# A change to a kernel

A Trainium2 kernel in raw Bass. Each change is traced through the code before it is run; then its result is given, and at the end why.

## The inputs

From the reference program:

~~~python
D_MODEL = 1024
BATCH = 1
SEQ = 1024
DEPTH = 1
DEC_BATCH = 8
DEC_SEQ = 1
PAST_LEN = 1024
PAGE_SIZE = 128
N_META = 16
BLOCK = 128
FOX_HEADS = 8
FOX_DH = 64
FOX_W = FOX_HEADS * FOX_DH
GLA_HEADS = 4
GLA_DK = 64
GLA_DV = 128
GLA_K = GLA_HEADS * GLA_DK
GLA_V = GLA_HEADS * GLA_DV
GLA_RANK = 16
GLA_TAU = 16.0
D_FF = ((-(-8 * D_MODEL // 3) + 255) // 256) * 256
LN_EPS = 1e-5
NORM_EPS = 1e-6
NEG_INF = -1e30
ALPHA = (2.0 * DEPTH) ** 0.25
BETA = (8.0 * DEPTH) ** -0.25
IN_SPLITS = (FOX_W, FOX_W, FOX_W, FOX_HEADS, GLA_K, GLA_K, GLA_V, GLA_V, GLA_RANK, D_MODEL, D_MODEL)
N_IN = sum(IN_SPLITS)
kernel_name = 'fox_gla_hybrid_step'
_drawn_inputs = setup_inputs
def setup_inputs(seed: int = 0) -> dict:
    key = jax.random.key(seed)
    ks = jax.random.split(key, 24)
    n_pages = PAST_LEN // PAGE_SIZE
    n_used = DEC_BATCH * n_pages
    n_pool = n_used + max(1, n_used // 4)
    nrm = lambda k, shape, s: jax.random.normal(k, shape, jnp.float32) * s
    page_table = jax.random.permutation(ks[5], n_pool)[:n_used].reshape(DEC_BATCH, n_pages).astype(jnp.int32)
    return {
        'x_prompt': nrm(ks[0], (BATCH, SEQ, D_MODEL), 1.0),
        'x_sample': nrm(ks[1], (DEC_BATCH, DEC_SEQ, D_MODEL), 1.0),
        'cache_k': nrm(ks[2], (DEPTH, n_pool, PAGE_SIZE, FOX_HEADS, FOX_DH), 1.0),
        'cache_v': nrm(ks[3], (DEPTH, n_pool, PAGE_SIZE, FOX_HEADS, FOX_DH), 1.0),
        'cache_lf': jax.nn.log_sigmoid(nrm(ks[4], (DEPTH, n_pool, PAGE_SIZE, FOX_HEADS), 1.0)),
        'state_gla': nrm(ks[6], (DEPTH, DEC_BATCH, GLA_HEADS, GLA_DK, GLA_DV), 1.0),
        'page_table': page_table,
        'meta': nrm(ks[7], (N_META, D_MODEL), 1.0),
        'w_in': nrm(ks[8], (DEPTH, D_MODEL, N_IN), D_MODEL ** -0.5),
        'b_f': nrm(ks[9], (DEPTH, FOX_HEADS), 0.1),
        'w_a2': nrm(ks[10], (DEPTH, GLA_RANK, GLA_K), GLA_RANK ** -0.5),
        'b_a': nrm(ks[11], (DEPTH, GLA_K), 0.1),
        'gla_norm_g': 1.0 + nrm(ks[12], (DEPTH, GLA_DV), 0.1),
        'w_pa': nrm(ks[13], (DEPTH, FOX_W, D_MODEL), FOX_W ** -0.5),
        'w_pb': nrm(ks[14], (DEPTH, GLA_V, D_MODEL), GLA_V ** -0.5),
        'w_o': nrm(ks[15], (DEPTH, D_MODEL, D_MODEL), D_MODEL ** -0.5 * BETA),
        'ln1_g': 1.0 + nrm(ks[16], (DEPTH, D_MODEL), 0.1),
        'ln1_b': nrm(ks[17], (DEPTH, D_MODEL), 0.05),
        'w_gate': nrm(ks[18], (DEPTH, D_MODEL, D_FF), D_MODEL ** -0.5),
        'w_up': nrm(ks[19], (DEPTH, D_MODEL, D_FF), D_MODEL ** -0.5),
        'w_down': nrm(ks[20], (DEPTH, D_FF, D_MODEL), D_FF ** -0.5 * BETA),
        'ln2_g': 1.0 + nrm(ks[21], (DEPTH, D_MODEL), 0.1),
        'ln2_b': nrm(ks[22], (DEPTH, D_MODEL), 0.05),
    }
def setup_inputs(seed=0):
    import zlib
    import numpy as np
    out = dict(_drawn_inputs(seed))
    spreads = {}
    factors = {'gla_norm_g': 3.72}
    for name, (base, spread) in spreads.items():
        noise = np.random.default_rng([zlib.crc32(name.encode()), seed]).standard_normal(out[name].shape)
        drawn = base * np.exp(spread * noise) if base else spread * noise
        out[name] = jnp.asarray(drawn.astype(out[name].dtype))
    for name, factor in factors.items():
        out[name] = (out[name] * factor).astype(out[name].dtype)
    return out
~~~

## The kernel

This version passes the check below. Parts that the changes do not touch are left out, as marked.

~~~python
from contextlib import ExitStack
import numpy as np
import concourse.bass as bass
from concourse import mybir
F32 = mybir.dt.float32
F32R = mybir.dt.float32r
BF16 = mybir.dt.bfloat16
I32 = mybir.dt.int32
ALU = mybir.AluOpType
ACT = mybir.ActivationFunctionType
AX = mybir.AxisListType.X
P = 128
D = 1024
KT = D // P
META, SEQ, NB = 16, 1024, 8
TP = META + SEQ
T = TP + NB
NT = 9
TAIL = TP - 8 * P
CHUNKS = [(0, 352), (352, 352), (704, 344)]
FH, DH = 8, 64
FW = FH * DH
GH, GDK, GDV = 4, 64, 128
GK, GV = GH * GDK, GH * GDV
RANK = 16
TAU = 16.0
DFF = 2816
PAGE, NPAGE = 128, 8
NPOOL = 80
ALPHA = 2.0 ** 0.25
NEG = -1e30
O_FA = 3 * FW
O_QB = O_FA + FH
O_KB = O_QB + GK
O_VB = O_KB + GK
O_RB = O_VB + GV
O_AL = O_RB + GV
O_GA = O_AL + RANK
O_GB = O_GA + D
RING = 3
PAN_QKV = 1
PAN_GLA = PAN_QKV + 12
PAN_MERGE = PAN_GLA + 12
PAN_O = PAN_MERGE + 24
PAN_FFN = PAN_O + 8
FGROUPS = DFF // (2 * P)
PANELS = PAN_FFN + 6 * FGROUPS
ROW_ALR = 32
def width(t):
    return P if t < 8 else TAIL
SEG = 384
SEGS = -(-TP // SEG)
NI = 2 * NT
PER_SEG = SEG // P
GROUPS = 2 * SEGS
def probability_tiles():
    out = []
    for k in range(GROUPS):
        h, s = divmod(k, SEGS)
        q0, q1 = SEG * s, min(SEG * (s + 1), TP)
        n = -(-q1 // P)
        for t in range(n):
            c0 = max(q0, P * t)
            out.append((k, t, h, t, c0, q1 - c0, t == n - 1))
    return out
TILES = probability_tiles()
NTILE = len(TILES)
TILES_TO = [sum(x[0] <= k for x in TILES) for k in range(GROUPS)]
ITEM_AT = {3: [0, 1, 2], 6: [0, 2, 4], 9: [0, 3, 6]}
def group_size(k):
    return sum(x[0] == k for x in TILES)
class Banks:
    def __init__(self):
        self.n, self.at, self.per = [0] * 8, None, [0] * 8
    def loop(self, register, per):
        self.base, self.at, self.per = list(self.n), register, per
    def end(self, times):
        assert [a - b for a, b in zip(self.n, self.base)] == self.per, (self.n, self.base, self.per)
        self.n = [b + times * p for b, p in zip(self.base, self.per)]
        self.at, self.per = None, [0] * 8
    def before(self, b):
        return self.n[b] + (self.at * self.per[b] if self.at is not None and self.per[b] else 0)
    def after(self, b):
        return self.n[b] + 1 + (self.at * self.per[b] if self.at is not None and self.per[b] else 0)
    def use(self, b):
        self.n[b] += 1
XT_BANKS = [(2 * t + g) % 8 for t in range(NT) for g in range(2)]
K_TURN, V_TURN = [6, 7, 6], [7, 3, 4]
PAIR_PER = [2, 2, 2, 2, 2, 1, 2, 2]
G_LG, G_KTURN, G_VTURN = [6, 7, 6], [6, 7, 6], [[7, 6, 7], [6, 7, 6]]
G_VB, G_OS = [6, 7, 6, 7], 6
GLA_PER = [9, 4, 8, 4, 9, 8, 15, 11]
FFN_PER = [5, 5, 5, 5, 5, 5, 3, 3]
MEAN_BANKS, SQ_BANKS = [6, 7, 6], [7, 6, 7]
A3, B3 = [0, 1, 2], [3, 4, 5]
OUT_BANKS = [6, 7, 0, 1, 2, 3, 4, 5]
SILU = ACT.Silu
KV_STORES = 6
def build(nc, IN, OUT):
    es = ExitStack()
    with es:
        sems = {}
        def sem(name):
            if name not in sems:
                sems[name] = es.enter_context(nc.semaphore(name))
            return sems[name]
        bank_full = [sem(f"bank_full{b}") for b in range(8)]
        bank_free = [sem(f"bank_free{b}") for b in range(8)]
        raw_loaded = [sem(f"raw_loaded{s}") for s in range(RING)]
        psum = es.enter_context(nc.psum_tensor("psum", [P, 8, 512], F32))
        top = [-(-nc.sbuf_base // 32) * 32]
        def size(shape, dt):
            n = int(np.prod(shape[1:])) * (2 if dt == BF16 else 4)
            return -(-n // 32) * 32
        def keep(name, shape, dt=F32):
            t = nc.alloc_sbuf_tensor_at(name, shape, dt, offset=top[0])
            top[0] += size(shape, dt)
            return t
        def region(offset, limit):
            at = [offset]
            def put(name, shape, dt=F32):
                t = nc.alloc_sbuf_tensor_at(name, shape, dt, offset=at[0])
                at[0] += size(shape, dt)
                assert at[0] <= offset + limit, (name, at[0] - offset, limit)
                return t
            return put
# ... lines 127 to 130 left out
        identr = keep("identr", [P, P], F32R)
# ... lines 132 to 140 left out
        OHB = top[0]
        oh = keep("oh", [P, 8, T], F32R)
        OLB = top[0]
# ... lines 144 to 146 left out
        HALF = 4 * T * 4
        EARLY, WA = size([P, P], F32) + 3 * size([P, P], BF16), size([RANK, GK], F32)
# ... lines 149 to 154 left out
        RE = R1 + R1N - EARLY - WA
# ... lines 156 to 167 left out
        C_AFTER = R1 + size([P, T], F32) + 3 * size([NB, FW], F32) + 128 + 32
        qh, ql, kh, kl = (a(x, [P, T], F32R) for x in ("qh", "ql", "kh", "kl"))
        cb, vh, vl = b("cb", [P, 2, TP]), b("vh", [P, T], F32R), b("vl", [P, T], F32R)
        vx, k_tok = c("vx", [P, NT, 3 * DH]), c("k_tok", [P, NT, P])
        pt, of = c("pt", [P, 3, SEG]), c("of", [P, 2, SEG])
        nmT = c("nmT", [2, 2, SEG], F32R)
        nmax, nms = c("nmax", [P, NI]), c("nms", [P, NI, 2], F32R)
        negc_tok, nck = c("negc_tok", [P, NT, FH]), c("nck", [P, NT, 2])
# ... lines 176 to 211 left out
        negc_dram = nc.dram_tensor("negc_scratch", [FH, TP], F32, kind="Internal").ap()
        def bank(b):
            return psum[:, b, :]
        def wt(buf, slot, k):
            return buf[:, slot, k * P:(k + 1) * P]
        def f(ap):
            return ap.bitcast(F32)
        def apart(engine):
            engine.sem_inc(sem(f"apart_{str(engine.engine).split('.')[-1]}"), 1)
# ... lines 221 to 224 left out
            def small(dst, src):
                sp.dma_start(dst, src, allow_slow_non_contiguous=True).then_inc(sem("params_loaded"), 16)
            def halves(slot, parts):
                for dst, src in parts:
                    sp.dma_start(dst, src).then_inc(raw_loaded[slot], 16)
            def columns(slot, w, col):
                src = w.rearrange("(k p) n -> p k n", p=P)
                dst = raw[:, slot, :].rearrange("p (k n) -> p k n", n=P)
                halves(slot, [(dst[:, 4 * m:4 * m + 4, :], src[:, 4 * m:4 * m + 4, bass.ds(col, P)])
                              for m in range(2)])
            def panel_free(p):
                if isinstance(p, int) and p < RING:
                    return
                sp.wait_ge(sem("panel_split"), p - RING + 1)
                if not isinstance(p, int):
                    apart(sp)
# ... lines 241 to 270 left out
            def spread(j):
                sp.dma_start(cb[:, :, :], negc_dram[bass.ds(2 * j, 2), :].partition_broadcast(P))\
                    .then_inc(sem("cb_loaded"), 16)
# ... lines 274 to 282 left out
                sp.wait_ge(sem("scores_read"), NI * j)
# ... lines 284 to 288 left out
            def page(n, p):
                at = n * NPAGE + p
                return sp.value_load(pages[0:1, at:at + 1], min_val=0, max_val=NPOOL - 1)
            def fill(n):
                cache = IN["cache_k"][0] if n < NB else IN["cache_v"][0]
                if n >= 3:
                    sp.wait_ge(sem("kv_used"), n - 2)
                for p in range(NPAGE):
                    sp.dma_start(kv[n % 3][:, p, :],
                                 cache[bass.ds(page(n % NB, p), 1), :, :, :].rearrange("a k h d -> (a k) (h d)"))\
                        .then_inc(sem(f"kv_loaded{n % 3}"), 16)
            for n in range(2 * NB):
                fill(n)
            def state_load(i):
                for hh_ in range(2):
                    sp.dma_start(sst[64 * hh_:64 * hh_ + 64, :, :],
                                 IN["state_gla"][0][:, bass.ds(2 * i + hh_, 1), :, :]
                                 .rearrange("b h d v -> d (b h) v")).then_inc(sem("sst_loaded"), 16)
            def gla_panels(i):
                for m, col in enumerate([O_QB + P * i, O_KB + P * i, O_VB + 2 * P * i, O_VB + 2 * P * i + P,
                                         O_RB + 2 * P * i, O_RB + 2 * P * i + P]):
                    panel_free(PAN_GLA + 6 * i + m)
                    columns((1 + m) % RING, w_in, col)
# ... lines 312 to 322 left out
            def merge_panels(m):
                panel_free(PAN_MERGE + 3 * m)
                columns(1, w_in, O_GA + P * m)
                panel_free(PAN_MERGE + 3 * m + 1)
                columns(2, w_in, O_GB + P * m)
                panel_free(PAN_MERGE + 3 * m + 2)
                dst = raw[:, 0, :].rearrange("p (k n) -> p k n", n=P)
                halves(0, [(dst[:, 4 * g:4 * g + 4, :],
                            IN[name][0].rearrange("(k p) n -> p k n", p=P)[:, :, bass.ds(P * m, P)])
                           for g, name in enumerate(["w_pa", "w_pb"])])
# ... lines 333 to 348 left out
        def _(pool):
# ... lines 350 to 373 left out
            pool.wait_ge(made, 9)
            pool.tensor_copy(identr[:, :], ident[:, :]).then_inc(made, 1)
            pool.wait_ge(made, 10)
            pool.tensor_copy(onesr[:, :], ones[0:2, :]).then_inc(made, 1)
# ... lines 378 to 380 left out
            def split(s, use, p):
                pool.wait_ge(raw_loaded[s], 32 * use)
                if not (isinstance(p, int) and p < RING):
                    pool.wait_ge(sem("panel_used"), p - RING + 1)
                apart(pool)
                pool.tensor_copy(wh[:, s, :], raw[:, s, :]).then_inc(sem("panel_high"), 1)
                pool.wait_ge(sem("panel_high"), p + 1)
                pool.tensor_tensor(wl[:, s, :], raw[:, s, :], f(wh[:, s, :]), ALU.subtract)\
                    .then_inc(sem("panel_split"), 1)
# ... lines 390 to 395 left out
        def _(pe):
            B = Banks()
            mm = nc.tensor.matmul
            def take(b):
                if isinstance(B.before(b), int) and B.before(b) == 0:
                    return
                pe.wait_ge(bank_free[b], B.before(b))
            def give(b, ins):
                ins.then_inc(bank_full[b], 1)
                B.use(b)
            def settled(b):
                pe.wait_ge(bank_free[b], B.before(b))
            def job(p, slot, banks, ks, xs, release=True, before_chunk=None):
                if p is not None:
                    pe.wait_ge(sem("panel_split"), p + 1)
                for c, (c0, cw) in enumerate(CHUNKS):
                    b = banks[c]
                    take(b)
                    if before_chunk is not None:
                        before_chunk(c)
                    out = psum[:, b, 0:cw]
                    for n, k in enumerate(ks):
                        w = (wt(wh, slot, k), wt(wl, slot, k))
                        x = [h[:, xs[1][n], c0:c0 + cw] for h in xs[0]]
                        first = mm(out, w[0], x[0], start=(n == 0), stop=False)
                        if release and c == 0 and n == 0:
                            first.then_inc(sem("panel_used"), 1)
                        mm(out, w[0], x[1], start=False, stop=False)
                        last = mm(out, w[1], x[0], start=False, stop=(n == len(ks) - 1))
                    give(b, last)
            X8 = ((xh, xl), list(range(8)))
            ALL8 = list(range(8))
            pe.wait_ge(sem("ident_ready"), 1)
            for t in range(NT):
# ... lines 430 to 458 left out
            give(4, last)
            def turn(parts, banks, extra):
                def one(out, src, cols):
                    if len(src) == 1:
                        return nc.tensor.transpose(out, src[0][:, cols], ident[:, :])
                    mm(out, src[0][:, cols], identr[:, :], start=True, stop=False)
                    return mm(out, src[1][:, cols], identr[:, :], start=False, stop=True)
                for g, b in enumerate(banks):
                    take(b)
                    for t in range(4 * g, min(4 * g + 4, NT)):
                        w = width(t)
                        last = one(psum[0:w, b, (t - 4 * g) * P:(t - 4 * g + 1) * P], parts,
                                   slice(t * P, t * P + w))
                    if g == 2:
                        for m, e in enumerate(extra):
                            last = one(psum[0:NB, b, (m + 1) * P:(m + 2) * P], e, slice(TP, T))
                    give(b, last)
            with pe.Fori(0, 4) as j:
                B.loop(j, PAIR_PER)
                p = PAN_QKV + 3 * j
                job(p, 1, A3, ALL8, X8)
                job(p + 1, 2, B3, ALL8, X8)
                job(p + 2, 0, A3, ALL8, X8)
                def scores(n):
                    h, i = divmod(n, NT)
                    nq, nk = width(i), min(P * (i + 1), TP)
                    rows = slice(DH * h, DH * h + DH)
                    if n > 0:
                        pe.wait_ge(sem("scores_read"), NI * j + n)
                        if nq < P:
                            apart(pe)
                    for c0 in range(0, nk, 512):
                        c1 = min(c0 + 512, nk)
                        last = mm(psum[0:nq, c0 // 512, 0:c1 - c0], qh[rows, i * P:i * P + nq],
                                  kh[rows, c0:c1], start=True, stop=(c1 != nk))
                    d0 = i * P - c0
                    last = mm(psum[0:nq, c0 // 512, d0:d0 + nq], identb[0:nq, 0:nq], later[0:nq, 0:nq],
                              start=False, stop=True)
                    last.then_inc(sem("scores_full"), 1)
                def group_scores(k):
                    for n in range(PER_SEG * k, PER_SEG * k + PER_SEG):
                        scores(n)
                def rows_of(k):
                    if k > 0:
                        pe.wait_ge(sem("rows_ready"), GROUPS * j + k)
                    pe.wait_ge(sem("max_split"), GROUPS * j + k + 1)
                    for q in range(PER_SEG):
                        n = PER_SEG * k + q
                        nq = width(n % NT)
                        if nq < P:
                            apart(pe)
                        last = mm(psum[0:2, 7, q * P:q * P + nq], nms[0:nq, n, :], identr[0:nq, 0:nq],
                                  start=True, stop=True)
                    last.then_inc(sem("rows_full"), 1)
                def tile_scores(x):
                    k, l, h, t, c0, n, _ = TILES[x]
                    rows, w, b = slice(DH * h, DH * h + DH), width(t), 3 + x % 2
                    if x >= 2:
                        pe.wait_ge(sem("probs_ready"), NTILE * j + x - 1)
                    if l == 0:
                        pe.wait_ge(sem("rows_ready"), GROUPS * j + k + 1)
                    if w < P:
                        apart(pe)
                    out, off = psum[0:w, b, 0:n], c0 % SEG
                    keys, queries = slice(P * t, P * t + w), slice(c0, c0 + n)
                    mm(out, kh[rows, keys], qh[rows, queries], start=True, stop=False)
                    mm(out, kh[rows, keys], ql[rows, queries], start=False, stop=False)
                    mm(out, kl[rows, keys], qh[rows, queries], start=False, stop=False)
                    diagonal = c0 == P * t
                    last = mm(out, onesr[:, 0:w], nmT[:, k % 2, off:off + n], start=False, stop=not diagonal)
                    if diagonal:
                        m = min(P, n)
                        last = mm(psum[0:w, b, 0:m], identb[0:w, 0:w], early[0:w, 0:m], start=False,
                                  stop=True)
                    last.then_inc(sem("tile_full"), 1)
                def mix(x):
                    k, l, h, t, c0, n, end = TILES[x]
                    w, b, off = width(t), 5 + k % 2, c0 % SEG
                    if l == 0 and k >= 2:
                        pe.wait_ge(sem("o_read"), GROUPS * j + k - 1)
                    pe.wait_ge(sem("probs_ready"), NTILE * j + x + 1)
                    if w < P:
                        apart(pe)
                    last = mm(psum[:, b, off:off + n], vx[0:w, t, DH * h:DH * h + P], pt[0:w, x % 3, 0:n],
                              start=(t == 0), stop=end)
                    last.then_inc(sem("mixed_in"), 1)
                for b in B3:
                    settled(b)
                turn((kh, kl), K_TURN, [(kh, kl), (qh, ql)])
                for b in A3:
                    settled(b)
                group_scores(0)
                turn((vh, vl), V_TURN, [(vh, vl)])
                group_scores(1)
                for b in range(8):
                    settled(b)
                rows_of(0)
                for x in range(NTILE):
                    k, l = TILES[x][0:2]
                    tile_scores(x)
                    if k + 2 < GROUPS and l in ITEM_AT[group_size(k)]:
                        scores(PER_SEG * (k + 2) + ITEM_AT[group_size(k)].index(l))
                    if k + 1 < GROUPS and l == 1:
                        rows_of(k + 1)
                    if x > 0:
                        mix(x - 1)
                mix(NTILE - 1)
                pe.wait_ge(sem("o_read"), GROUPS * j + GROUPS)
                B.end(4)
            for n in range(NB):
                b = n % 2
                take(b)
                settled(6)
# ... lines 572 to 582 left out
            pe.wait_ge(sem("lf_loaded"), 16 * NB * NPAGE)
# ... lines 584 to 601 left out
            take(7)
            def sample_values(n):
                f_, b = NB + n, n % 2
                pe.wait_ge(sem(f"kv_loaded{f_ % 3}"), 16 * NPAGE * (f_ // 3 + 1))
                take(b)
                for p in range(NPAGE):
                    last = mm(psum[0:FH, b, :], ss[:, n, p, :], kv[f_ % 3][:, p, :], start=(p == 0),
                              stop=(p == NPAGE - 1))
                give(b, last)
            def sample_outputs(n):
                settled(n % 2)
                for m in range(4):
                    last = mm(psum[:, 7, m * NB + n:m * NB + n + 1], own_v[n % 2][:, m * P:(m + 1) * P],
                              ones[0:FH, 0:1], start=True, stop=True)
                return last
# ... lines 617 to 661 left out
                def outputs(c):
                    n, b = width(c), 4 + c % 2
                    take(b)
                    settled(2 * (c % 2))
                    if c > 0:
                        pe.wait_ge(sem("stp_ready"), 8 * i + c)
                    for h in range(2):
                        o = psum[:, b, h * P:h * P + n]
                        last = mm(o, vb_tok[0:n, c, h * P:(h + 1) * P], gsc[0:n, c % 2, h, 0:n], start=True,
                                  stop=(c == 0))
                        if c > 0:
                            last = mm(o, stp[:, c % 2, h, :], qe[:, c * P:c * P + n], start=False, stop=True)
                    give(b, last)
# ... lines 675 to 773 left out
        def _(act):
            B = Banks()
            do = nc.scalar.activation
            def filled(b):
                act.wait_ge(bank_full[b], B.after(b))
            def read(b, ins):
                ins.then_inc(bank_free[b], 1)
                B.use(b)
            def settled(b):
                act.wait_ge(bank_free[b], B.before(b))
            def skip(banks):
                for b in banks:
                    B.use(b)
# ... lines 787 to 802 left out
            act.wait_ge(sem("fe"), 1)
            do(fe[:, :], fe[:, :], ACT.Exp, scale=-1.0).then_inc(sem("fe"), 1)
            act.wait_ge(sem("fe"), 2)
            do(fe[:, :], fe[:, :], ACT.Ln, bias=1.0).then_inc(sem("fe"), 1)
            skip([3, 4])
            settled(3)
# ... lines 809 to 814 left out
            with act.Fori(0, 4) as j:
                B.loop(j, PAIR_PER)
                def high_halves(dst, banks, scale, also=None):
                    for c, (c0, cw) in enumerate(CHUNKS):
                        filled(banks[c])
                        if c == 2 and also is not None:
                            also(banks[c])
                        do(dst[:, c0:c0 + cw], psum[:, banks[c], 0:cw], ACT.Copy, scale=scale)\
                            .then_inc(sem("qkv_high"), 1)
                        B.use(banks[c])
                high_halves(qh, A3, DH ** -0.5)
                high_halves(kh, B3, 1.0)
                def sample_values(b):
                    do(svT[:, bass.ds(j, 1), :], psum[:, b:b + 1, TP - CHUNKS[2][0]:T - CHUNKS[2][0]], ACT.Copy)\
                        .then_inc(sem("svT_ready"), 1)
                high_halves(vh, A3, 1.0, sample_values)
                skip(K_TURN)
                for g, b in enumerate(V_TURN):
                    filled(b)
# ... lines 834 to 849 left out
                for h in range(2):
                    act.dma_start(o[0:8 * P, bass.ds(P * j + DH * h, DH)].rearrange("(t p) c -> p t c", p=P),
                                  vx[:, 0:8, 2 * DH * h:2 * DH * h + DH]).then_inc(sem("kv_stored"), 16)
                    act.dma_start(o[8 * P:TP, bass.ds(P * j + DH * h, DH)],
                                  vx[0:TAIL, 8, 2 * DH * h:2 * DH * h + DH]).then_inc(sem("kv_stored"), 16)
                def row_copy(k):
                    act.wait_ge(sem("rows_full"), GROUPS * j + k + 1)
                    n = min(SEG, TP - SEG * (k % SEGS))
                    do(nmT[:, k % 2, 0:n], psum[0:2, 7, 0:n], ACT.Copy).then_inc(sem("rows_ready"), 1)
                def outputs_high(k):
                    act.wait_ge(sem("o_read"), GROUPS * j + k + 1)
                    h, s = divmod(k, SEGS)
                    rows, n = slice(DH * h, DH * h + DH), min(SEG, TP - SEG * s)
                    do(oh[rows, bass.ds(j, 1), SEG * s:SEG * s + n], of[rows, k % 2:k % 2 + 1, 0:n], ACT.Copy)\
                        .then_inc(sem("oh_ready"), 1)
                act.wait_ge(sem("nck_ready"), j + 1)
                row_copy(0)
                for x, (k, l, h, t, c0, n, _) in enumerate(TILES):
                    w = width(t)
                    act.wait_ge(sem("tile_full"), NTILE * j + x + 1)
                    if x >= 3:
                        act.wait_ge(sem("mixed_in"), NTILE * j + x - 2)
                    do(pt[0:w, x % 3, 0:n], psum[0:w, 3 + x % 2, 0:n], ACT.Exp, bias=nck[0:w, t, h:h + 1])\
                        .then_inc(sem("probs_ready"), 1)
                    if k + 1 < GROUPS and l == 1:
                        row_copy(k + 1)
                    if k > 0 and l == 2:
                        outputs_high(k - 1)
                outputs_high(GROUPS - 1)
                act.wait_ge(sem("kv_stored"), KV_STORES * 16 * (j + 1))
                B.end(4)
# ... lines 881 to 893 left out
                        .then_inc(sem("lf_loaded"), 16)
            skip([n % 2 for n in range(NB)] + [2, 3, 4, 5])
            act.wait_ge(sem("sdiff_ready"), 2)
            do(spr[:, :, :], spr[:, :, :], ACT.Exp).then_inc(sem("sprobs_ready"), 1)
            do(ss[:, :, :, :], ss[:, :, :, :], ACT.Exp).then_inc(sem("sprobs_ready"), 1)
            skip([6, 7] + [n % 2 for n in range(NB)])
            act.wait_ge(sem("samples_done"), 1)
            with act.Fori(0, 2) as i:
# ... lines 902 to 909 left out
                act.wait_ge(sem("gy_abs"), 3 * i + 3)
                do(gy[:, :], gy[:, :], ACT.Exp, scale=-1.0).then_inc(sem("gy_ln"), 1)
                act.wait_ge(sem("gy_ln"), 2 * i + 1)
                do(gy[:, :], gy[:, :], ACT.Ln, bias=1.0).then_inc(sem("gy_ln"), 1)
                act.wait_ge(sem("lg_ready"), i + 1)
                do(eg[:, :], gx[:, TP:T], ACT.Exp, scale=1.0 / TAU).then_inc(sem("eg_ready"), 1)
# ... lines 916 to 1020 left out
                def squares(c):
                    c0, cw = CHUNKS[c]
                    act.wait_ge(sem(f"{tag}_dev"), 2 * c + 1)
                    for q in range(2):
                        if q == 1:
                            act.wait_ge(sem(f"{tag}_dev"), 2 * c + 2)
                        if c == 2 and q == 0:
                            act.wait_ge(sem(f"{tag}_root"), 1)
                        do(ysq[:, c % 2, 4 * q:4 * q + 4, 0:cw], mixed[:, 4 * q:4 * q + 4, c0:c0 + cw],
                           ACT.Square).then_inc(sem(f"{tag}_sq"), 1)
                def root(c):
                    c0, cw = CHUNKS[c]
                    b = SQ_BANKS[c]
                    filled(b)
                    ins = do(yrst[:, c0:c0 + cw], psum[:, b, 0:cw], ACT.Sqrt, scale=1.0 / D,
                             bias=eps[:, eps_col:eps_col + 1])
                    read(b, ins)
# ... lines 1038 to 1095 left out
        def _(dve):
            B = Banks()
            ve = nc.vector
            def filled(b):
                dve.wait_ge(bank_full[b], B.after(b))
            def read(b, ins):
                ins.then_inc(bank_free[b], 1)
                B.use(b)
            def settled(b):
                dve.wait_ge(bank_free[b], B.before(b))
            def skip(banks):
                for b in banks:
                    B.use(b)
            chain = [0]
            def link(ins):
                chain[0] += 1
                ins.then_inc(sem("dve_steps"), 1)
                dve.wait_ge(sem("dve_steps"), chain[0])
# ... lines 1114 to 1129 left out
            dve.wait_ge(sem("fe"), 3)
            ve.tensor_tensor(lfT[:, :], lfT[:, :], fe[:, :], ALU.subtract).then_inc(sem("lf_ready"), 1)
            dve.wait_ge(sem("lf_ready"), 1)
            ve.tensor_tensor_scan(negc[:, :], lones[:, :], lfT[:, 0:TP], 0.0, ALU.mult, ALU.subtract)\
# ... lines 1134 to 1141 left out
            read(4, ve.tensor_copy(negc_tok[:, 0:8, :], psum[:, 4, 0:8 * FH].rearrange("p (t h) -> p t h", h=FH)))
            settled(4)
            dve.sem_inc(sem("negc_turned"), 1)
            with dve.Fori(0, 4) as j:
                B.loop(j, PAIR_PER)
                def low_halves(dst, high, banks, n, scale):
                    for c, (c0, cw) in enumerate(CHUNKS):
                        filled(banks[c])
                        dve.wait_ge(sem("qkv_high"), 9 * j + 3 * n + c + 1)
                        read(banks[c], ve.scalar_tensor_tensor(
                            out=dst[:, c0:c0 + cw], in0=psum[:, banks[c], 0:cw], scalar=scale,
                            in1=f(high[:, c0:c0 + cw]), op0=ALU.mult, op1=ALU.subtract))
                low_halves(ql, qh, A3, 0, DH ** -0.5)
                low_halves(kl, kh, B3, 1, 1.0)
                ve.tensor_copy(nck[:, :, :], negc_tok[:, :, bass.ds(2 * j, 2)]).then_inc(sem("nck_ready"), 1)
                low_halves(vl, vh, A3, 2, 1.0)
                for g, b in enumerate(K_TURN):
                    filled(b)
                    if g < 2:
# ... lines 1161 to 1167 left out
                        ins = ve.tensor_copy(k_tok[0:TAIL, 8, :], psum[0:TAIL, b, 0:P])
                    read(b, ins)
                skip(V_TURN)
                dve.wait_ge(sem("cb_loaded"), 16 * j + 16)
                def maxima(n):
                    h, i = divmod(n, NT)
                    nq, nk = width(i), min(P * (i + 1), TP)
                    dve.wait_ge(sem("scores_full"), NI * j + n + 1)
                    apart(dve)
                    s = psum[0:nq, 0:3, :].rearrange("p b c -> p (b c)")[:, 0:nk]
                    ve.tensor_tensor_reduce(out=s, in0=s, in1=cb[0:nq, h, 0:nk], scale=-1.0, scalar=3e38,
                                            op0=ALU.add, op1=ALU.min, accum_out=nmax[0:nq, n:n + 1])\
                        .then_inc(sem("scores_read"), 1)
                def group_maxima(k):
                    for n in range(PER_SEG * k, PER_SEG * k + PER_SEG):
                        maxima(n)
                    dve.wait_ge(sem("scores_read"), NI * j + PER_SEG * (k + 1))
                    cols = slice(PER_SEG * k, PER_SEG * (k + 1))
                    ve.tensor_copy(nms[:, cols, 0], nmax[:, cols]).then_inc(sem("max_high"), 1)
                    dve.wait_ge(sem("max_high"), GROUPS * j + k + 1)
                    ve.tensor_tensor(nms[:, cols, 1], nmax[:, cols], f(nms[:, cols, 0]), ALU.subtract)\
                        .then_inc(sem("max_split"), 1)
                def outputs(k):
                    h, s = divmod(k, SEGS)
                    rows, sums, n = slice(DH * h, DH * h + DH), slice(DH - DH * h, 2 * DH - DH * h), \
                        min(SEG, TP - SEG * s)
                    dve.wait_ge(sem("mixed_in"), NTILE * j + TILES_TO[k])
                    ve.reciprocal(of[rows, k % 2, 0:n], psum[sums, 5 + k % 2, 0:n]).then_inc(sem("recip"), 1)
                    dve.wait_ge(sem("recip"), GROUPS * j + k + 1)
                    ve.tensor_tensor(of[rows, k % 2, 0:n], of[rows, k % 2, 0:n], psum[rows, 5 + k % 2, 0:n],
                                     ALU.mult).then_inc(sem("o_read"), 1)
                def outputs_low(k):
                    dve.wait_ge(sem("oh_ready"), GROUPS * j + k + 1)
                    h, s = divmod(k, SEGS)
                    rows, n = slice(DH * h, DH * h + DH), min(SEG, TP - SEG * s)
                    cols = slice(SEG * s, SEG * s + n)
                    ve.tensor_tensor(ol[rows, bass.ds(j, 1), cols], of[rows, k % 2:k % 2 + 1, 0:n],
                                     f(oh[rows, bass.ds(j, 1), cols]), ALU.subtract).then_inc(sem("ol_ready"), 1)
                group_maxima(0)
                group_maxima(1)
                for k in range(GROUPS):
                    if k + 2 < GROUPS:
                        group_maxima(k + 2)
                    if k > 0:
                        outputs_low(k - 1)
                    outputs(k)
                outputs_low(GROUPS - 1)
                dve.wait_ge(sem("ol_ready"), GROUPS * (j + 1))
                dve.wait_ge(sem("kv_stored"), KV_STORES * 16 * (j + 1))
                B.end(4)
            dve.sem_inc(sem("o_done"), 1)
            dve.wait_ge(sem("stok"), 8)
            link(ve.tensor_tensor(sqk[:, :], sq_tok[:, :], sk_tok[:, :], ALU.mult))
            link(ve.tensor_reduce(sself[:, :], sqk[:, :].rearrange("b (h d) -> b h d", d=DH), AX, ALU.add))
            def diagonal(src, n):
                ve.tensor_tensor(dself[:, :, :], src[:, :].unsqueeze(1).to_broadcast([NB, NB, FH]),
                                 ident[0:NB, 0:NB].unsqueeze(2).to_broadcast([NB, NB, FH]), ALU.mult)\
                    .then_inc(sem("dself_ready"), 1)
                dve.wait_ge(sem("dself_ready"), n)
# ... lines 1227 to 1236 left out
            dve.wait_ge(sem("lf_loaded"), 16 * NB * NPAGE)
# ... lines 1238 to 1300 left out
            with dve.Fori(0, 2) as i:
                B.loop(i, GLA_PER)
                steps = [0]
                PER = 27
                def step(ins, n=None):
                    steps[0] += 1
                    ins.then_inc(sem("gla_steps"), 1)
                    dve.wait_ge(sem("gla_steps"), PER * i + steps[0])
# ... lines 1309 to 1513 left out
                def lows(c):
                    if not low_too:
                        return
                    c0, cw = CHUNKS[c]
                    for q in range(2):
                        four = slice(4 * q, 4 * q + 4)
                        dve.wait_ge(sem("x1_high"), 2 * c + q + 1)
                        ve.tensor_tensor(xl[:, four, c0:c0 + cw], mixed[:, four, c0:c0 + cw],
                                         f(xh[:, four, c0:c0 + cw]), ALU.subtract).then_inc(sem("x1_split"), 1)
# ... lines 1523 to 1569 left out
_OUTS = [("y_prompt", (1, SEQ, D)), ("y_sample", (NB, 1, D)),
# ... lines 1571 to 1574 left out
def kernel(**inputs):
# ... lines 1576 to 1580 left out
    for name in inputs:
        a = _np.ascontiguousarray(inputs[name])
        arrays[f"in_{name}"] = a
        ins[name] = nc.dram_tensor(f"in_{name}", a.shape, mybir.dt.from_np(a.dtype), kind="ExternalInput").ap()
    for name, shape in _OUTS:
        outs[name] = nc.dram_tensor(f"out_{name}", shape, F32, kind="ExternalOutput").ap()
# ... lines 1587 to 1590 left out
~~~

## The check

Each version is built for the chip and then run in the instruction-level simulator with its race detector on. The run must end, and the outputs must be finite and agree with the reference within bounds. A version can fail by a data race, a semaphore race, a deadlock, NaN or inf, wrong values, a read of memory that it has not written, or a refusal by the build. The simulator fills memory that was never written with NaN and refuses most reads of bytes that still belong to an earlier tile.

## Change 1, to the kernel above

~~~diff
--- before.py
+++ after.py
@@ -66,9 +66,11 @@
 TILES = probability_tiles()
 NTILE = len(TILES)
 TILES_TO = [sum(x[0] <= k for x in TILES) for k in range(GROUPS)]
-ITEM_AT = {3: [0, 1, 2], 6: [0, 2, 4], 9: [0, 3, 6]}
-def group_size(k):
-    return sum(x[0] == k for x in TILES)
+FIRST = [min(x for x in range(NTILE) if TILES[x][0] == k) for k in range(GROUPS)] + [NTILE]
+ITEM_AT = {0: 6, 2: 7, 4: 8, 6: 9, 8: 10, 10: 11, 12: 12, 14: 13, 16: 14, 19: 15, 21: 16, 23: 17}
+ROWS_AT = {1: 1, 7: 2, 15: 3, 18: 4, 25: 5}
+OUT_AT = [x + 4 for x in FIRST[1:GROUPS]]
+ST_BANKS, LAG, RING_P = [3, 4, 7], 2, 4
 class Banks:
     def __init__(self):
         self.n, self.at, self.per = [0] * 8, None, [0] * 8
@@ -85,8 +87,8 @@
     def use(self, b):
         self.n[b] += 1
 XT_BANKS = [(2 * t + g) % 8 for t in range(NT) for g in range(2)]
-K_TURN, V_TURN = [6, 7, 6], [7, 3, 4]
-PAIR_PER = [2, 2, 2, 2, 2, 1, 2, 2]
+K_TURN, V_TURN = [6, 7, 5], [6, 7, 5]
+PAIR_PER = [1, 1, 1, 2, 2, 4, 2, 2]
 G_LG, G_KTURN, G_VTURN = [6, 7, 6], [6, 7, 6], [[7, 6, 7], [6, 7, 6]]
 G_VB, G_OS = [6, 7, 6, 7], 6
 GLA_PER = [9, 4, 8, 4, 9, 8, 15, 11]
@@ -169,7 +171,7 @@
         qh, ql, kh, kl = (a(x, [P, T], F32R) for x in ("qh", "ql", "kh", "kl"))
         cb, vh, vl = b("cb", [P, 2, TP]), b("vh", [P, T], F32R), b("vl", [P, T], F32R)
         vx, k_tok = c("vx", [P, NT, 3 * DH]), c("k_tok", [P, NT, P])
-        pt, of = c("pt", [P, 3, SEG]), c("of", [P, 2, SEG])
+        pt, of = c("pt", [P, RING_P, SEG]), c("of", [P, 2, SEG])
         nmT = c("nmT", [2, 2, SEG], F32R)
         nmax, nms = c("nmax", [P, NI]), c("nms", [P, NI, 2], F32R)
         negc_tok, nck = c("negc_tok", [P, NT, FH]), c("nck", [P, NT, 2])
@@ -405,7 +407,7 @@
                 B.use(b)
             def settled(b):
                 pe.wait_ge(bank_free[b], B.before(b))
-            def job(p, slot, banks, ks, xs, release=True, before_chunk=None):
+            def job(p, slot, banks, ks, xs, release=True, before_chunk=None, half=None, after=None):
                 if p is not None:
                     pe.wait_ge(sem("panel_split"), p + 1)
                 for c, (c0, cw) in enumerate(CHUNKS):
@@ -422,7 +424,11 @@
                             first.then_inc(sem("panel_used"), 1)
                         mm(out, w[0], x[1], start=False, stop=False)
                         last = mm(out, w[1], x[0], start=False, stop=(n == len(ks) - 1))
+                        if half is not None and n == 3:
+                            half(c)
                     give(b, last)
+                    if after is not None:
+                        after(c)
             X8 = ((xh, xl), list(range(8)))
             ALL8 = list(range(8))
             pe.wait_ge(sem("ident_ready"), 1)
@@ -476,17 +482,16 @@
             with pe.Fori(0, 4) as j:
                 B.loop(j, PAIR_PER)
                 p = PAN_QKV + 3 * j
-                job(p, 1, A3, ALL8, X8)
-                job(p + 1, 2, B3, ALL8, X8)
-                job(p + 2, 0, A3, ALL8, X8)
-                def scores(n):
+                def scores(n, at=0):
                     h, i = divmod(n, NT)
                     nq, nk = width(i), min(P * (i + 1), TP)
                     rows = slice(DH * h, DH * h + DH)
                     if n > 0:
                         pe.wait_ge(sem("scores_read"), NI * j + n)
-                        if nq < P:
-                            apart(pe)
+                    if nk > 2 * 512:
+                        pe.wait_ge(sem("rows_ready"), GROUPS * j + sum(x <= at for x in ROWS_AT) + 1)
+                    if nq < P:
+                        apart(pe)
                     for c0 in range(0, nk, 512):
                         c1 = min(c0 + 512, nk)
                         last = mm(psum[0:nq, c0 // 512, 0:c1 - c0], qh[rows, i * P:i * P + nq],
@@ -495,9 +500,6 @@
                     last = mm(psum[0:nq, c0 // 512, d0:d0 + nq], identb[0:nq, 0:nq], later[0:nq, 0:nq],
                               start=False, stop=True)
                     last.then_inc(sem("scores_full"), 1)
-                def group_scores(k):
-                    for n in range(PER_SEG * k, PER_SEG * k + PER_SEG):
-                        scores(n)
                 def rows_of(k):
                     if k > 0:
                         pe.wait_ge(sem("rows_ready"), GROUPS * j + k)
@@ -507,14 +509,16 @@
                         nq = width(n % NT)
                         if nq < P:
                             apart(pe)
-                        last = mm(psum[0:2, 7, q * P:q * P + nq], nms[0:nq, n, :], identr[0:nq, 0:nq],
+                        last = mm(psum[0:2, 2, q * P:q * P + nq], nms[0:nq, n, :], identr[0:nq, 0:nq],
                                   start=True, stop=True)
                     last.then_inc(sem("rows_full"), 1)
                 def tile_scores(x):
                     k, l, h, t, c0, n, _ = TILES[x]
-                    rows, w, b = slice(DH * h, DH * h + DH), width(t), 3 + x % 2
-                    if x >= 2:
-                        pe.wait_ge(sem("probs_ready"), NTILE * j + x - 1)
+                    rows, w, b = slice(DH * h, DH * h + DH), width(t), ST_BANKS[x % 3]
+                    if x >= 3:
+                        pe.wait_ge(sem("probs_ready"), NTILE * j + x - 2)
+                    elif b == 7:
+                        settled(7)
                     if l == 0:
                         pe.wait_ge(sem("rows_ready"), GROUPS * j + k + 1)
                     if w < P:
@@ -535,36 +539,47 @@
                     k, l, h, t, c0, n, end = TILES[x]
                     w, b, off = width(t), 5 + k % 2, c0 % SEG
                     if l == 0 and k >= 2:
-                        pe.wait_ge(sem("o_read"), GROUPS * j + k - 1)
+                        pe.wait_ge(sem("o_read"), GROUPS * j + k)
+                    if x == 0:
+                        for q in (5, 6, 7):
+                            settled(q)
                     pe.wait_ge(sem("probs_ready"), NTILE * j + x + 1)
                     if w < P:
                         apart(pe)
-                    last = mm(psum[:, b, off:off + n], vx[0:w, t, DH * h:DH * h + P], pt[0:w, x % 3, 0:n],
+                    last = mm(psum[:, b, off:off + n], vx[0:w, t, DH * h:DH * h + P], pt[0:w, x % RING_P, 0:n],
                               start=(t == 0), stop=end)
                     last.then_inc(sem("mixed_in"), 1)
+                job(p, 1, A3, ALL8, X8)
+                pe.wait_ge(sem("o_read"), GROUPS * j + 1)
+                job(p + 1, 2, B3, ALL8, X8)
+                def first_scores(c):
+                    if c == 0:
+                        for b in A3:
+                            settled(b)
+                        pe.wait_ge(bank_free[4], B.before(4))
+                        pe.wait_ge(bank_free[3], B.before(3))
+                    if c == 1:
+                        pe.wait_ge(bank_free[5], B.before(5))
+                    scores(2 * c)
+                job(p + 2, 0, B3, ALL8, X8, half=first_scores, after=lambda c: scores(2 * c + 1))
+                turn((kh, kl), K_TURN, [(kh, kl), (qh, ql)])
+                rows_of(0)
                 for b in B3:
                     settled(b)
-                turn((kh, kl), K_TURN, [(kh, kl), (qh, ql)])
-                for b in A3:
-                    settled(b)
-                group_scores(0)
                 turn((vh, vl), V_TURN, [(vh, vl)])
-                group_scores(1)
-                for b in range(8):
-                    settled(b)
-                rows_of(0)
                 for x in range(NTILE):
-                    k, l = TILES[x][0:2]
                     tile_scores(x)
-                    if k + 2 < GROUPS and l in ITEM_AT[group_size(k)]:
-                        scores(PER_SEG * (k + 2) + ITEM_AT[group_size(k)].index(l))
-                    if k + 1 < GROUPS and l == 1:
-                        rows_of(k + 1)
-                    if x > 0:
-                        mix(x - 1)
-                mix(NTILE - 1)
-                pe.wait_ge(sem("o_read"), GROUPS * j + GROUPS)
+                    if x in ITEM_AT:
+                        scores(ITEM_AT[x], x)
+                    if x in ROWS_AT:
+                        rows_of(ROWS_AT[x])
+                    if x >= LAG:
+                        mix(x - LAG)
+                for x in range(NTILE - LAG, NTILE):
+                    mix(x)
+                pe.wait_ge(sem("scores_read"), NI * (j + 1))
                 B.end(4)
+            pe.wait_ge(sem("o_read"), 4 * GROUPS + 1)
             for n in range(NB):
                 b = n % 2
                 take(b)
@@ -827,7 +842,7 @@
                 def sample_values(b):
                     do(svT[:, bass.ds(j, 1), :], psum[:, b:b + 1, TP - CHUNKS[2][0]:T - CHUNKS[2][0]], ACT.Copy)\
                         .then_inc(sem("svT_ready"), 1)
-                high_halves(vh, A3, 1.0, sample_values)
+                high_halves(vh, B3, 1.0, sample_values)
                 skip(K_TURN)
                 for g, b in enumerate(V_TURN):
                     filled(b)
@@ -855,9 +870,9 @@
                 def row_copy(k):
                     act.wait_ge(sem("rows_full"), GROUPS * j + k + 1)
                     n = min(SEG, TP - SEG * (k % SEGS))
-                    do(nmT[:, k % 2, 0:n], psum[0:2, 7, 0:n], ACT.Copy).then_inc(sem("rows_ready"), 1)
+                    do(nmT[:, k % 2, 0:n], psum[0:2, 2, 0:n], ACT.Copy).then_inc(sem("rows_ready"), 1)
                 def outputs_high(k):
-                    act.wait_ge(sem("o_read"), GROUPS * j + k + 1)
+                    act.wait_ge(sem("o_read"), GROUPS * j + k + 2)
                     h, s = divmod(k, SEGS)
                     rows, n = slice(DH * h, DH * h + DH), min(SEG, TP - SEG * s)
                     do(oh[rows, bass.ds(j, 1), SEG * s:SEG * s + n], of[rows, k % 2:k % 2 + 1, 0:n], ACT.Copy)\
@@ -867,14 +882,14 @@
                 for x, (k, l, h, t, c0, n, _) in enumerate(TILES):
                     w = width(t)
                     act.wait_ge(sem("tile_full"), NTILE * j + x + 1)
-                    if x >= 3:
-                        act.wait_ge(sem("mixed_in"), NTILE * j + x - 2)
-                    do(pt[0:w, x % 3, 0:n], psum[0:w, 3 + x % 2, 0:n], ACT.Exp, bias=nck[0:w, t, h:h + 1])\
+                    if x >= RING_P:
+                        act.wait_ge(sem("mixed_in"), NTILE * j + x - RING_P + 1)
+                    do(pt[0:w, x % RING_P, 0:n], psum[0:w, ST_BANKS[x % 3], 0:n], ACT.Exp, bias=nck[0:w, t, h:h + 1])\
                         .then_inc(sem("probs_ready"), 1)
-                    if k + 1 < GROUPS and l == 1:
-                        row_copy(k + 1)
-                    if k > 0 and l == 2:
-                        outputs_high(k - 1)
+                    if x in ROWS_AT:
+                        row_copy(ROWS_AT[x])
+                    if x in OUT_AT:
+                        outputs_high(OUT_AT.index(x))
                 outputs_high(GROUPS - 1)
                 act.wait_ge(sem("kv_stored"), KV_STORES * 16 * (j + 1))
                 B.end(4)
@@ -1142,10 +1157,12 @@
             read(4, ve.tensor_copy(negc_tok[:, 0:8, :], psum[:, 4, 0:8 * FH].rearrange("p (t h) -> p t h", h=FH)))
             settled(4)
             dve.sem_inc(sem("negc_turned"), 1)
+            dve.sem_inc(sem("o_read"), 1)
             with dve.Fori(0, 4) as j:
                 B.loop(j, PAIR_PER)
-                def low_halves(dst, high, banks, n, scale):
-                    for c, (c0, cw) in enumerate(CHUNKS):
+                def low_halves(dst, high, banks, n, scale, chunks=(0, 1, 2)):
+                    for c in chunks:
+                        c0, cw = CHUNKS[c]
                         filled(banks[c])
                         dve.wait_ge(sem("qkv_high"), 9 * j + 3 * n + c + 1)
                         read(banks[c], ve.scalar_tensor_tensor(
@@ -1154,7 +1171,38 @@
                 low_halves(ql, qh, A3, 0, DH ** -0.5)
                 low_halves(kl, kh, B3, 1, 1.0)
                 ve.tensor_copy(nck[:, :, :], negc_tok[:, :, bass.ds(2 * j, 2)]).then_inc(sem("nck_ready"), 1)
-                low_halves(vl, vh, A3, 2, 1.0)
+                dve.wait_ge(sem("cb_loaded"), 16 * j + 16)
+                def maxima(n):
+                    h, i = divmod(n, NT)
+                    nq, nk = width(i), min(P * (i + 1), TP)
+                    dve.wait_ge(sem("scores_full"), NI * j + n + 1)
+                    apart(dve)
+                    s = psum[0:nq, 0:3, :].rearrange("p b c -> p (b c)")[:, 0:nk]
+                    ve.tensor_tensor_reduce(out=s, in0=s, in1=cb[0:nq, h, 0:nk], scale=-1.0, scalar=3e38,
+                                            op0=ALU.add, op1=ALU.min, accum_out=nmax[0:nq, n:n + 1])\
+                        .then_inc(sem("scores_read"), 1)
+                def max_split(k):
+                    dve.wait_ge(sem("scores_read"), NI * j + PER_SEG * (k + 1))
+                    cols = slice(PER_SEG * k, PER_SEG * (k + 1))
+                    ve.tensor_copy(nms[:, cols, 0], nmax[:, cols]).then_inc(sem("max_high"), 1)
+                    dve.wait_ge(sem("max_high"), GROUPS * j + k + 1)
+                    ve.tensor_tensor(nms[:, cols, 1], nmax[:, cols], f(nms[:, cols, 0]), ALU.subtract)\
+                        .then_inc(sem("max_split"), 1)
+                def group_maxima(k):
+                    for n in range(PER_SEG * k, PER_SEG * k + PER_SEG):
+                        maxima(n)
+                    max_split(k)
+                maxima(0)
+                low_halves(vl, vh, B3, 2, 1.0, [0])
+                maxima(1)
+                maxima(2)
+                max_split(0)
+                low_halves(vl, vh, B3, 2, 1.0, [1])
+                maxima(3)
+                maxima(4)
+                low_halves(vl, vh, B3, 2, 1.0, [2])
+                maxima(5)
+                max_split(1)
                 for g, b in enumerate(K_TURN):
                     filled(b)
                     if g < 2:
@@ -1168,25 +1216,6 @@
                         ins = ve.tensor_copy(k_tok[0:TAIL, 8, :], psum[0:TAIL, b, 0:P])
                     read(b, ins)
                 skip(V_TURN)
-                dve.wait_ge(sem("cb_loaded"), 16 * j + 16)
-                def maxima(n):
-                    h, i = divmod(n, NT)
-                    nq, nk = width(i), min(P * (i + 1), TP)
-                    dve.wait_ge(sem("scores_full"), NI * j + n + 1)
-                    apart(dve)
-                    s = psum[0:nq, 0:3, :].rearrange("p b c -> p (b c)")[:, 0:nk]
-                    ve.tensor_tensor_reduce(out=s, in0=s, in1=cb[0:nq, h, 0:nk], scale=-1.0, scalar=3e38,
-                                            op0=ALU.add, op1=ALU.min, accum_out=nmax[0:nq, n:n + 1])\
-                        .then_inc(sem("scores_read"), 1)
-                def group_maxima(k):
-                    for n in range(PER_SEG * k, PER_SEG * k + PER_SEG):
-                        maxima(n)
-                    dve.wait_ge(sem("scores_read"), NI * j + PER_SEG * (k + 1))
-                    cols = slice(PER_SEG * k, PER_SEG * (k + 1))
-                    ve.tensor_copy(nms[:, cols, 0], nmax[:, cols]).then_inc(sem("max_high"), 1)
-                    dve.wait_ge(sem("max_high"), GROUPS * j + k + 1)
-                    ve.tensor_tensor(nms[:, cols, 1], nmax[:, cols], f(nms[:, cols, 0]), ALU.subtract)\
-                        .then_inc(sem("max_split"), 1)
                 def outputs(k):
                     h, s = divmod(k, SEGS)
                     rows, sums, n = slice(DH * h, DH * h + DH), slice(DH - DH * h, 2 * DH - DH * h), \
@@ -1203,16 +1232,19 @@
                     cols = slice(SEG * s, SEG * s + n)
                     ve.tensor_tensor(ol[rows, bass.ds(j, 1), cols], of[rows, k % 2:k % 2 + 1, 0:n],
                                      f(oh[rows, bass.ds(j, 1), cols]), ALU.subtract).then_inc(sem("ol_ready"), 1)
-                group_maxima(0)
-                group_maxima(1)
-                for k in range(GROUPS):
-                    if k + 2 < GROUPS:
-                        group_maxima(k + 2)
-                    if k > 0:
-                        outputs_low(k - 1)
+                group_maxima(2)
+                outputs(0)
+                group_maxima(3)
+                outputs_low(0)
+                outputs(1)
+                group_maxima(4)
+                outputs_low(1)
+                outputs(2)
+                group_maxima(5)
+                outputs_low(2)
+                for k in range(3, GROUPS):
                     outputs(k)
-                outputs_low(GROUPS - 1)
-                dve.wait_ge(sem("ol_ready"), GROUPS * (j + 1))
+                    outputs_low(k)
                 dve.wait_ge(sem("kv_stored"), KV_STORES * 16 * (j + 1))
                 B.end(4)
             dve.sem_inc(sem("o_done"), 1)
~~~

### Trace

1. Hunks in order.
 - Tables: `FIRST`, `ROWS_AT`, `OUT_AT`, `ST_BANKS`, `LAG`, `RING_P` are new, and `ITEM_AT` is redefined.
 - `K_TURN`, `V_TURN` and `PAIR_PER` change.
 - `pt` grows to four slots, +1536 bytes per partition.
 - PE: `job` gains `half` and `after`. Scores 0 to 5 move inside the V job, which now uses `B3`. Rows move to bank 2, tiles rotate over 3, 4, 7, and mixes lag by 2. The loop-end wait changes, and `o_read` thresholds rise by one.
 - ACT: V reads `B3`, `row_copy` reads bank 2, the `pt` ring is 4, and `outputs_high` follows `OUT_AT`.
 - DVE: one extra `o_read`, maxima interleaved with V lows, reordered outputs, and the `ol_ready` wait removed.

2. Tables. Six groups have 3, 6, 9, 3, 6, 9 tiles, so `NTILE` = 36, `FIRST` = [0,3,9,18,21,27,36] and `OUT_AT` = [7,13,22,25,31]. `ITEM_AT` issues scores 6 to 17 once each. `ROWS_AT` issues rows 1 to 5.

3. Bank counts. The Q job gives 0,1,2 once. K and V jobs give 3,4,5 twice. The turns give 6,7,5 twice. The sum is [1,1,1,2,2,4,2,2] = `PAIR_PER`. ACT and DVE use or skip the same list, so `B.end` holds on all three.

4. Are q and k ready for the early scores? Scores 0,1 read columns below 256 (chunk 0), 2,3 below 512 (chunk 1), and 4,5 below 768 (chunk 2). `first_scores(0)` settles `A3` and waits on banks 4 and 3. At c = 1 it waits on bank 5, whose count then names the K use. Each such `bank_free` comes from a DVE read made after `qkv_high`, which orders the ACT write too.

5. Can the V job and DVE block each other? DVE goes maxima 0, V low 0, maxima 1, 2, split 0, low 1, maxima 3, 4, low 2, maxima 5, split 1. PE goes score 0, end of chunk 0, score 1, score 2 in chunk 1, 3, score 4 in chunk 2, 5. Score 1 needs maxima 0. Score 2 needs maxima 1, behind the already given chunk 0. Score 4 needs maxima 3, behind chunk 1. No cycle. The earlier `cb_loaded` wait depends on `scores_read` of the earlier trip. The remaining SP lines there are left out.

6. Bank 2: Q chunk 2, rows, and only scores with nk = 1040 (n = 8 and 17) use it. `rows_of(0)` follows the settled `A3`. Score 8 at x = 4 waits for `rows_ready` 6j+2, so row copy 1 has finished. `rows_of(2)` at x = 7 waits for `max_split` 6j+3, hence maxima 8. Score 17 at x = 23 counts keys 1, 7, 15, 18, so it waits for 6j+5; `rows_of(5)` at 25 waits for split 5. The next trip's Q job is behind tile 27's wait for 6j+6.

7. Tile banks and turns. Tiles 0, 1 use banks 3, 4 after `settled`; tile 2 uses bank 7 after `settled(7)`. Tile x >= 3 waits for x-2 probabilities, which includes tile x-3. Mix 0 settles 5, 6, 7, so the V turn has been read and `vx` written. Turn V's reads of `vh`, `vl` follow `settled` on `B3`. The lines that consume the turned samples are partly left out.

8. `pt`: ACT at x waits for x-3 mixes, i.e. mix x-4, the old tenant of slot x % 4. `nmT`: copy 4 at x = 18 follows `tile_full` 19, so group 2's tiles have finished; copy 5 at 25 follows group 3. Both slots are safe.

9. `o_read` offset. One increment precedes the loop. The K job waits for 6j+1, all outputs of earlier trips. Mix of group 2 waits for 6j+2 (outputs 0), group 5 for 6j+5 (outputs 3). `outputs_high(k)` waits for 6j+k+2. After the loop 4·6+1 = 25. The counts agree.

10. Deadlock in the tile loop? `outputs(0)` needs mix 2, issued at x = 4, after score 8. Score 10 (x = 8) needs maxima 9, behind `outputs(0)`. Score 13 (x = 14) needs maxima 12, behind `outputs(1)`, mix 8 at x = 10, and `outputs_high(0)` at ACT x = 7. Score 16 (x = 21) needs maxima 15, behind `outputs(2)`, mix 17 at x = 19. `outputs_high(3)` at ACT x = 25 comes after `row_copy(5)`, and split 5 precedes `outputs_low(2)`, whose high half is at x = 22. Each need is met earlier.

11. `of` reuse: `outputs(2)` follows `outputs_low(0)`, which waited for ACT's high copy; `outputs(4)` follows low 2; `outputs(5)` follows low 3. Across trips, `nck` is rewritten after `outputs_low(5)`'s `oh_ready` wait, behind all Exps.

12. Waits removed. PE's all-bank `settled` is replaced as in steps 4, 6 and 7. PE's `o_read` wait becomes the pre-K wait and the one for 25. DVE loses `dve.wait_ge(sem("ol_ready"), GROUPS * (j + 1))`. What still orders the last low half? After `outputs_low(5)` only `kv_stored` is waited for, and that counts ACT's DMAs of `vx` and others. Then comes `dve.sem_inc(sem("o_done"), 1)`.

13. That increment is not attached to the last `tensor_tensor`. The Trainium skill's PSUM page says a sequencer-only increment can fire once earlier instructions are dispatched, not complete. The printed kernel allows for this with the wait `settled(4)` before `dve.sem_inc(sem("negc_turned"), 1)`. So `o_done` can now be raised while the last instruction still reads `of[.., 1, ..]` and `oh` and writes `ol`. Before, `ol_ready` 24 closed exactly this.

14. Who relies on `o_done`? Its waiters are in lines left out. It is a visible signal at the attention phase's end; `fill(n)` for n < 3 shows no wait of its own on reuse, and `kv` placement is not printed. If a waiter writes over `of` or reads `ol`, nothing orders it with the last low half. Later attached DVE increments may order the much later merge, but not an immediate waiter.

15. Inside the loop the same removal is harmless: trip j+1 writes other columns of `ol`, and before those bytes of `of` are overwritten DVE has waited for increments of its own later instructions, such as `scores_read` and `max_high`. The new `dve.sem_inc(sem("o_read"), 1)` guards no data in flight beyond `settled(4)`. `pt` growth is small; the region's limit is not printed.

16. Weighing. Bank, ring and semaphore counts all close, and no deadlock is found. The one opening is `o_done` without completion of the final `outputs_low(5)`, which leads to an unordered access if its waiter reuses that memory. The forecast is a data race, held with moderate confidence because the waiter is not printed.

Verdict before the run: it fails with a data race (chance of passing: 50 in 100).

### Result

The version failed with a data race.

~~~text
RaceCondition: Single-core race (core 0)
WRITE(lfp_106) without proper synchronization with prior op READ(of_95) which is DVE instruction #354, but this WRITE is only synchronized with DVE instructions through #353. The current op is SDMA packets on HWDGE queue of Activation (qActDynamicHW) engines 0,1,2,3,4,5,6,7,8,9,10,11,12,13,14,15 (#53 on engine 0).
Prior Instruction I-8329 : DVE TensorTensor out=[dt.float32r@ol_66_set:R[DVE_tmp_8336][[8384, 64], [1, 272]]] in=[dt.float32@of_95_set+49536:[[768, 64], [1, 272]], dt.float32@oh_65_set:R[DVE_tmp_8334][[8384, 64], [1, 272]]] op=AluOpType.subtract  update:S[ol_ready]++1
Current Instruction I-6820 : ACT DMACopy out=[dt.float32@lfp_106_set+192:[[512, 128], [1, 8]], R64[Activation_bcreg0_lo:Activation_bcreg0_hi]] in=[dt.float32@in_cache_lf_set:R[Activation_tmp_6818][[8, 128], [1, 8]], R64[Activation_bcreg0_lo:Activation_bcreg0_hi]] queue=qActDynamicHW mode=Copy oob_is_err=True cce_op=AluOpType.bypass single_packet=False ant_dge_precooked=True  update:S[lf_loaded]+=16
~~~

## Trying a fix

Steps 12 to 14 found it. DVE #354, the last `outputs_low(5)` subtract, still reads `of_95`, while the Activation queue's `lf_loaded` DMA into `lfp_106` is synchronized only through #353. The repair must wait for that subtract's own `ol_ready` increment before `o_done`; restoring the wait inside the loop is unnecessary.

~~~diff
--- before.py
+++ after.py
@@ -1248,4 +1248,5 @@
                 dve.wait_ge(sem("kv_stored"), KV_STORES * 16 * (j + 1))
                 B.end(4)
+            dve.wait_ge(sem("ol_ready"), 4 * GROUPS)
             dve.sem_inc(sem("o_done"), 1)
             dve.wait_ge(sem("stok"), 8)
~~~

Each trip raises `ol_ready` six times, so 4 * GROUPS = 24 is reached exactly when the last subtract completes, and `o_done` then covers it. The wait stands after work of the same engine that always finishes, so it adds no deadlock. The remaining risk is a second race that the first one hid, in the sample phase or between trips, such as a bank reused by the left-out lines. The closed counts of the trace speak against it. Chance of passing: 77 in 100.

The patched version passed the check.

The run confirms that awaiting the last `ol_ready` increment before `o_done` removes the race, and the check reports no second fault; the patched version was not run on a chip. The patch cures the fault. It keeps the per-trip wait out of the loop, so the whole change stands, and gives up only the chance for work behind `o_done` to begin before the last subtract completes.

## Why change 1 failed

The deciding rule is from the Trainium skill's PSUM page: a sequencer-only increment can fire while earlier engine instructions are still in flight. Before the change, the deleted `dve.wait_ge(sem("ol_ready"), GROUPS * (j + 1))` protected the plain `sem_inc`. A chip would lack the order too, so the DMA could overwrite `of` before it is read; whether the timing loses there was not run. The waiter for `o_done` is not printed, so the link through it is likely.

The trace in hindsight. The forecast of a data race was right. Steps 12 and 13 decided it, and both hold: the removed `ol_ready` wait leaves `o_done` able to rise before the last `outputs_low(5)` completes. Step 14 rested on left-out lines; it named `of` as memory that might be overwritten but not the writer, and mentioned `kv` only as a possibility. The result settles it: the write goes to `lfp`, over `of`. Step 15 also holds: the patched version passed without the wait inside the loop.

To carry over. When a software-pipelined loop is reordered and an end-of-trip wait is dropped, check each plain `sem_inc` that follows the loop. Where a waiter on it relies on instructions of the last trip, their completion must be ensured before the increment, for example by a wait on their own semaphore or by a drain, or the signal must sit on the producing instruction or on a later compute instruction of the same engine. This holds even where the dropped wait looks redundant inside the loop.
